# A change to a kernel

A Trainium2 kernel in Tile for eight cores. Each change is traced through the code before it is run; then its result is given, and at the end why.

## The inputs

From the reference program:

~~~python
D_MODEL = 1024
BATCH = 1
SEQ = 1024
DEPTH = 1
PLE_DIM = 256
LN_EPS = 1e-5
DEEPNORM_ALPHA = (2 * DEPTH) ** 0.25
DEEPNORM_BETA = (8 * DEPTH) ** -0.25
GM_CHUNK = 128
GM_GROUPS = 8
GM_WIDTH = D_MODEL
GM_GROUP_DIM = GM_WIDTH // GM_GROUPS
SSD_INNER = 2 * D_MODEL
SSD_HEAD_DIM = 64
SSD_HEADS = SSD_INNER // SSD_HEAD_DIM
SSD_GROUPS = 8
SSD_HEADS_PER_GROUP = SSD_HEADS // SSD_GROUPS
SSD_STATE = 128
SSD_CONV = 4
SSD_CHUNK = 128
SSD_CONV_DIM = SSD_INNER + 2 * SSD_GROUPS * SSD_STATE
PEER_HEADS = 8
PEER_NKEYS = 128
PEER_EXPERTS = PEER_NKEYS * PEER_NKEYS
PEER_DKEY = 256
PEER_HALF = PEER_DKEY // 2
PEER_TOPK = 16
PEER_TOKEN_BLOCK = 128
N_BRANCHES = 2
IN_COLS = 2 * GM_WIDTH + SSD_INNER + SSD_CONV_DIM + SSD_HEADS + N_BRANCHES * D_MODEL
kernel_name = 'hybrid_gmlp_ssd_peer_block'
_first_inputs = setup_float32
_narrow_inputs = setup_float32
~~~

The reference program's inputs, by name, type and shape, before any split over the cores:

~~~text
x: bfloat16 [1, 1024, 1024]
p: bfloat16 [1, 1, 1024, 256]
w_in: bfloat16 [1, 1024, 10272]
b_gate: bfloat16 [1, 2048]
gm_ln_g: bfloat16 [1, 1024]
gm_ln_b: bfloat16 [1, 1024]
gm_w_s: bfloat16 [1, 8, 128, 128]
gm_b_s: bfloat16 [1, 8, 128]
gm_w_out: bfloat16 [1, 1024, 1024]
ssd_conv_w: bfloat16 [1, 4, 4096]
ssd_conv_b: bfloat16 [1, 4096]
ssd_dt_bias: bfloat16 [1, 32]
ssd_a_log: bfloat16 [1, 32]
ssd_d: bfloat16 [1, 32]
ssd_norm_w: bfloat16 [1, 2048]
ssd_w_out: bfloat16 [1, 2048, 1024]
w_o: bfloat16 [1, 1024, 1024]
ln1_g: bfloat16 [1, 1024]
ln1_b: bfloat16 [1, 1024]
peer_w_q: bfloat16 [1, 1024, 2048]
peer_k1: bfloat16 [1, 8, 128, 128]
peer_k2: bfloat16 [1, 8, 128, 128]
peer_u: bfloat16 [1, 16384, 1024]
peer_v: bfloat16 [1, 16384, 1024]
ple_w_proj: bfloat16 [1, 256, 1024]
ple_w_gate: bfloat16 [1, 1024, 1024]
ple_b_gate: bfloat16 [1, 1024]
ln2_g: bfloat16 [1, 1024]
ln2_b: bfloat16 [1, 1024]
~~~

## The kernel

This version passes the check below. Parts that the changes do not touch are left out, as marked.

~~~python
import concourse.bass as bass
from concourse import mybir
BF = mybir.dt.bfloat16
F32 = mybir.dt.float32
I32 = mybir.dt.int32
ALU = mybir.AluOpType
ACT = mybir.ActivationFunctionType
AX = mybir.AxisListType
ALPHA = 2.0 ** 0.25
EPS = 1e-5
DBG = False
_R8 = ("core_a", "core_b", "hbm")
def input_shard_spec():
    return {
        "p": (None, None, _R8, None),
        "b_gate": (None, _R8),
        "gm_ln_g": (None, _R8),
        "gm_ln_b": (None, _R8),
        "gm_w_s": (None, _R8, None, None),
        "gm_b_s": (None, _R8, None),
        "ssd_dt_bias": (None, _R8),
        "ssd_a_log": (None, _R8),
# ... lines 23 to 26 left out
def kernel(tc, ins, outs):
    nc = tc.nc
    v_, s_, g_, t_ = nc.vector, nc.scalar, nc.gpsimd, nc.tensor
    GRP = [list(range(8))]
    out = outs[0]
    def dbg(name, ap):
        if DBG:
            d = nc.dram_tensor("dbg_" + name, list(ap.shape), ap.dtype)
            nc.sync.dma_start(out=d[tuple(slice(None) for _ in ap.shape)], in_=ap)
    pool_cm = tc.sbuf_pool(name="M", bufs=1)
    psA_cm = tc.psum_pool(name="psA", bufs=2)
    psB_cm = tc.psum_pool(name="psB", bufs=4)
    with pool_cm as M, psA_cm as psA, psB_cm as psB:
        KB = 1024
        def T(name, shape, dt, off):
            return M.tile(shape, dt, name=name, offset=off)
        def bank(shape=(128, 512), dt=F32):
            return psB.tile(list(shape), dt, name="bk", tag="bk")
        def bank2(shape=(128, 1024), dt=F32):
            return psA.tile(list(shape), dt, name="mm2", tag="mm2")
        off = [181 * KB]
        def S(name, shape, dt):
            n = 1
            for a in shape[1:]:
                n *= a
            nb = n * (2 if dt == BF else 4)
            nb = (nb + 31) // 32 * 32
            t = T(name, shape, dt, off[0])
            off[0] += nb
            assert off[0] <= 200 * KB, off[0]
            return t
        ident = S("ident", [128, 128], BF)
        iota_b = S("iota_b", [128, 128], BF)
        iota_i = S("iota_i", [128, 128], I32)
# ... lines 61 to 63 left out
        identf = S("identf", [128, 128], F32)
        prm = S("prm", [128, 64], F32)
        hb = S("hb", [128, 12], BF)
        hbf = S("hbf", [128, 16], F32)
        kT = S("kT", [128, 16, 128], BF)
        x1T = S("x1T", [128, 8, 128], BF)
        base = S("base", [128, 1024], F32)
        small = S("small", [128, 64], F32)
        oh = [S("oh%d" % i, [128, 2, 4, 128], BF) for i in range(2)]
        g_.memset(ones[:], 1.0)
        g_.affine_select(out=ident[:], in_=ones[:], pattern=[[1, 128]], compare_op=ALU.is_equal, fill=0.0, base=0, channel_multiplier=-1)
        g_.affine_select(out=maskU[:], in_=ones[:], pattern=[[1, 128]], compare_op=ALU.is_ge, fill=0.0, base=0, channel_multiplier=-1)
        g_.affine_select(out=maskS[:], in_=ones[:], pattern=[[-1, 128]], compare_op=ALU.is_gt, fill=0.0, base=0, channel_multiplier=1)
        xT = T("xT", [128, 8, 1024], BF, 32 * KB)
        win = T("win", [128, 8, 1284], BF, 48 * KB)
        xtok = T("xtok", [128, 8, 1024], BF, 133 * KB)
        x = ins["x"]
        w_in2 = ins["w_in"][0, :, :]
        for i in range(4):
            nc.sync.dma_start(out=xtok[:, 2 * i:2 * i + 2, :], in_=x[0, 256 * i:256 * i + 256, :].rearrange("(c p) d -> p c d", p=128))
        pida = nc.scalar.partition_id()
        def wcol(q, dst0, n, col):
            q.dma_start(out=win[:, :, dst0:dst0 + n], in_=w_in2[:, col].rearrange("(k p) n -> p k n", p=128))
        wcol(nc.scalar, 0, 128, bass.ds(1024 + pida * 128, 128))
# ... lines 88 to 91 left out
        wcol(nc.scalar, 260, 128, bass.ds(6144 + pida * 128, 128))
        pid = nc.sync.partition_id()
        wcol(nc.sync, 388, 256, bass.ds(4096 + pid * 256, 256))
        prow = T("prow", [58, 128], BF, 165 * KB + 8 * KB)
        g_.memset(prow[:], 0.0)
        pidp = nc.gpsimd.partition_id()
        cw = ins["ssd_conv_w"]
        cb = ins["ssd_conv_b"]
        for i, (o, m, n) in enumerate([(3072, 128, 1), (2048, 128, 1), (0, 256, 2)]):
            g_.dma_start(out=prow[2 + i:2 + i + n, :], in_=cb[0, bass.ds(o + pidp * m, 128 * n)].rearrange("(j p) -> j p", p=128))
            for j in range(n):
                g_.dma_start(out=prow[6 + 4 * (i + j):10 + 4 * (i + j), :], in_=cw[0, :, bass.ds(o + 128 * j + pidp * m, 128)])
        nc.sync.dma_start(out=prow[0:2, :], in_=ins["b_gate"][0, :].rearrange("(j p) -> j p", p=128))
        nc.sync.dma_start(out=prow[22:23, :], in_=ins["gm_ln_g"][0:1, :])
        nc.sync.dma_start(out=prow[23:24, :], in_=ins["gm_ln_b"][0:1, :])
        nc.sync.dma_start(out=hb[:, 8:12], in_=ins["ssd_d"][0, :].partition_broadcast(128))
        nc.sync.dma_start(out=prow[26:34, :], in_=ins["ln1_g"][0, :].rearrange("(j p) -> j p", p=128))
        nc.sync.dma_start(out=prow[34:42, :], in_=ins["ln1_b"][0, :].rearrange("(j p) -> j p", p=128))
        nc.sync.dma_start(out=prow[42:58, :], in_=ins["ssd_norm_w"][0, :].rearrange("(j p) -> j p", p=128))
        wcol(nc.sync, 644, 256, bass.ds(2048 + pid * 256, 256))
        wcol(nc.sync, 900, 256, bass.ds(8224 + pid * 256, 256))
        wcol(nc.sync, 1156, 128, bass.ds(pid * 128, 128))
        g_.iota(iota_i[:], pattern=[[1, 128]], base=0, channel_multiplier=0)
        for c in range(8):
            pt = bank((128, 8, 128), BF)
            for k in range(8):
                t_.transpose(pt[:, k, :], in_=xtok[:, c, k * 128:(k + 1) * 128], identity=ident[:])
            if c % 2 == 0:
                v_.tensor_copy(out=xT[:, :, c * 128:(c + 1) * 128], in_=pt[:])
            else:
                s_.copy(out=xT[:, :, c * 128:(c + 1) * 128], in_=pt[:])
        v_.tensor_copy(out=iota_b[:], in_=iota_i[:])
        v_.tensor_copy(out=identf[:], in_=ident[:])
        v_.tensor_copy(out=hbf[:, 0:8], in_=hb[:, 0:8])
        def params():
            pp = bank((128, 58), BF)
            t_.transpose(pp[:], in_=prow[:], identity=ident[0:58, 0:58])
            v_.tensor_copy(out=prm[:, 0:58], in_=pp[:])
            v_.tensor_scalar(out=prm[:, 0:2], in0=prm[:, 0:2], scalar1=0.5, scalar2=None, op0=ALU.mult)
            for hp in range(2):
                for hh in range(2):
                    v_.tensor_copy(out=prm[64 * hh:64 * hh + 64, 24 + hp:25 + hp], in_=hb[64 * hh:64 * hh + 64, 8 + 2 * hp + hh:9 + 2 * hp + hh])
        A0 = 101 * KB
        raw = T("raw", [128, 4, 1028], BF, A0)
        acc = [T("acc%d" % i, [128, 1024], F32, A0 + 8224 + 4096 * i) for i in range(2)]
        cs = T("cs", [128, 4, 1024], BF, A0 + 16416)
        sendA = T("sendA", [128, 8, 3, 128], BF, A0 + 24608)
        B0 = 133 * KB
        eseg = T("eseg", [128, 8, 4, 128], BF, B0)
        eac = T("eac", [128, 8, 4, 128], BF, B0 + 8 * KB)
        xdt = T("xdt", [128, 8, 4, 64], BF, B0 + 16 * KB)
        xdtd = T("xdtd", [128, 8, 4, 64], BF, B0 + 20 * KB)
        zs = T("zs", [128, 2, 1024], BF, B0 + 24 * KB)
        uT = T("uT", [128, 1024], BF, B0 + 28 * KB)
        vg = T("vg", [128, 8, 128], BF, B0 + 30 * KB)
        C0 = 165 * KB
        rhsA = T("rhsA", [128, 32, 128], BF, C0)
        vhat = T("vhat", [128, 8, 128], BF, C0 + 10 * KB)
        Hf = T("Hf", [128, 256], F32, C0 + 12 * KB)
        diagD = T("diagD", [128, 2, 128], BF, C0 + 13 * KB)
        yzt = T("yzt", [128, 2], BF, C0 + 13 * KB + 512)
        sm1 = T("sm1", [128, 8, 8, 4], F32, C0 + 14 * KB)
        wmix = T("wmix", [128, 128], BF, C0 + 15 * KB)
        wmT = T("wmT", [128, 128], BF, C0 + 15 * KB + 256)
        bsb = T("bsb", [128, 128], BF, C0 + 15 * KB + 512)
        strv = T("strv", [16, 8, 128], F32, 200 * KB)
        sso = T("sso", [128, 16, 1024], BF, 69 * KB)
        nc.sync.dma_start(out=wmix[:], in_=ins["gm_w_s"][0, 0, :, :])
        nc.sync.dma_start(out=bsb[:], in_=ins["gm_b_s"][0, 0, :].partition_broadcast(128))
        for i in range(2):
            nc.sync.dma_start_transpose(out=kT[:, 8 * i:8 * i + 8, :].rearrange("p a b -> p (a b)"), in_=ins["peer_k%d" % (i + 1)][0, :, :, :].rearrange("h k d -> (h k) d"))
        UT = T("UT", [128, 8, 2048], BF, 0)
        pu = ins["peer_u"]
        for i in range(4):
            nc.sync.dma_start_transpose(out=UT[:, :, 512 * i:512 * i + 512], in_=pu[0, 512 * i:512 * i + 512, :])
        nc.sync.dma_start(out=sso[:, 0:8, :], in_=ins["ssd_w_out"][0, 0:1024, :].rearrange("(k p) n -> p k n", p=128))
        nc.sync.dma_start(out=sso[:, 8:16, :], in_=ins["ssd_w_out"][0, 1024:2048, :].rearrange("(k p) n -> p k n", p=128))
        dtr = sm1[:, 0]
        vb = []
        for grp in ((0, 1, 2), (3, 4, 5), (6, 7)):
            ps = bank((128, 3, 132))
            for i, c in enumerate(grp):
                for k in range(8):
                    t_.matmul(ps[:, i, :], lhsT=xT[:, k, c * 128:(c + 1) * 128], rhs=win[:, k, 0:132], start=(k == 0), stop=(k == 7))
            n = len(grp)
            c0 = grp[0]
            s_.activation(vg[:, c0:c0 + n, :], ps[:, 0:n, 0:128], ACT.Gelu_apprx_tanh)
            v_.tensor_tensor(out=dtr[:, c0:c0 + n, :], in0=ps[:, 0:n, 128:132], in1=hbf[:, 0:4].unsqueeze(1).to_broadcast([128, n, 4]), op=ALU.add)
        stat = T("stat", [128, 2, 8], F32, 204 * KB)
        v_.reduce_sum(out=stat[:, 0, :], in_=vg[:], axis=AX.X)
        v_.tensor_tensor(out=vhat[:], in0=vg[:], in1=vg[:], op=ALU.mult)
        v_.reduce_sum(out=stat[:, 1, :], in_=vhat[:], axis=AX.X)
        pst = bank((128, 128))
        t_.transpose(pst[0:16, :], in_=stat[:].rearrange("p a b -> p (a b)"), identity=identf[:])
        stT = T("stT", [16, 128], F32, 204 * KB + 64)
        v_.tensor_copy(out=stT[:], in_=pst[0:16, :])
        with tc.collective(replica_groups=GRP, shared_outs=[strv[:]], sems=1) as cc:
            inc = cc.remote_dma_broadcast_einops(strv[:], stT[:], remote_sem=cc.sems[0], repeat="R p f -> S p R f")
            cc.wait_inc(cc.sems[0], 16, acquire=[strv[:]])
        ab, ee, ll = sm1[:, 1], sm1[:, 2], sm1[:, 3]
        dtv, dtd = sm1[:, 4], sm1[:, 5]
# ... lines 193 to 195 left out
        v_.scalar_tensor_tensor(out=ab, in0=dtr, scalar=-1.0, in1=dtr, op0=ALU.mult, op1=ALU.max)
        s_.activation(ee, ab, ACT.Exp, scale=-1.0)
        s_.activation(hbf[:, 8:12], hbf[:, 4:8], ACT.Exp)
        s_.activation(ll, ee, ACT.Ln, bias=1.0)
        v_.scalar_tensor_tensor(out=dtv, in0=dtr, scalar=0.0, in1=ll, op0=ALU.max, op1=ALU.add)
        v_.scalar_tensor_tensor(out=dtA[:], in0=dtv, scalar=-1.0, in1=hbf[:, 8:12].unsqueeze(1).to_broadcast([128, 8, 4]), op0=ALU.mult, op1=ALU.mult)
        v_.tensor_copy(out=dtAb[:], in_=dtA[:])
        dA2 = dtA[:].rearrange("p a b -> p (a b)")
        for i in range(32):
            v_.tensor_scalar(out=rhsA[:, i, :], in0=maskU[:], scalar1=dA2[:, i:i + 1], scalar2=None, op0=ALU.mult)
        psd = bank((128, 2, 32))
        t_.matmul(psd[:, 0, :], lhsT=maskS[:], rhs=dtAb[:].rearrange("p a b -> p (a b)"), start=True, stop=True)
        t_.matmul(psd[:, 1, :], lhsT=ones[:], rhs=dtAb[:].rearrange("p a b -> p (a b)"), start=True, stop=True)
        s_.activation(sm1[:, 6:8].rearrange("p a b c -> p a (b c)"), psd[:], ACT.Exp)
        v_.tensor_tensor(out=dtd, in0=dtv, in1=dst, op=ALU.mult)
        for c in range(8):
            r = rhsA[:, 4 * c:4 * c + 4, :].rearrange("p a b -> p (a b)")
            p1 = bank()
            t_.matmul(p1[:], lhsT=maskS[:], rhs=r, start=True, stop=True)
            s_.activation(eseg[:, c].rearrange("p a b -> p (a b)"), p1[:], ACT.Exp)
            p2 = bank()
            t_.matmul(p2[:], lhsT=ones[:], rhs=r, start=True, stop=True)
            s_.activation(eac[:, c].rearrange("p a b -> p (a b)"), p2[:], ACT.Exp)
        params()
        v_.memset(raw[:, :, 0:3], 0.0)
        for i in range(4):
            ps = bank2()
            for hf in range(2):
                for k in range(8):
                    t_.matmul(ps[:, hf * 512:(hf + 1) * 512], lhsT=win[:, k, 132 + 128 * i:260 + 128 * i], rhs=xT[:, k, hf * 512:(hf + 1) * 512], start=(k == 0), stop=(k == 7))
                s_.copy(out=raw[:, i, 3 + hf * 512:3 + (hf + 1) * 512], in_=ps[:, hf * 512:(hf + 1) * 512])
            a = acc[i % 2]
            cwc = lambda k: prm[:, 6 + 4 * i + k:7 + 4 * i + k]
            v_.tensor_scalar(out=a[:], in0=raw[:, i, 0:1024], scalar1=cwc(0), scalar2=None, op0=ALU.mult)
            for k in range(1, 4):
                v_.scalar_tensor_tensor(out=a[:], in0=raw[:, i, k:k + 1024], scalar=cwc(k), in1=a[:], op0=ALU.mult, op1=ALU.add)
            s_.activation(cs[:, i, :], a[:], ACT.Silu, bias=prm[:, 2 + i:3 + i])
        def zg_pass():
            for j in range(4):
                for hf in range(2):
                    ps = bank()
                    c0 = 644 + 128 * j
                    for k in range(8):
                        t_.matmul(ps[:], lhsT=win[:, k, c0:c0 + 128], rhs=xT[:, k, hf * 512:(hf + 1) * 512], start=(k == 0), stop=(k == 7))
                    if j < 2:
                        s_.activation(zs[:, j, hf * 512:(hf + 1) * 512], ps[:], ACT.Silu)
                    else:
                        s_.activation(sendA[:, 4 * hf:4 * hf + 4, j - 2, :], ps[:].rearrange("p (a b) -> p a b", a=4), ACT.Tanh, scale=0.5, bias=prm[:, j - 2:j - 1])
        Btok = T("Btok", [128, 8, 128], BF, A0)
        cbm = T("cbm", [128, 8, 128], BF, A0 + 2 * KB)
        Hbf = T("Hbf", [128, 8, 256], BF, A0 + 4 * KB)
        sendB = T("sendB", [128, 8, 2, 128], BF, A0 + 8 * KB)
        pb = bank((128, 8, 128), BF)
        for c in range(8):
            t_.transpose(pb[:, c, :], in_=cs[:, 1, c * 128:(c + 1) * 128], identity=ident[:])
        s_.copy(out=Btok[:], in_=pb[:])
# ... lines 252 to 258 left out
        for h2 in range(2):
            px = bank((128, 4, 256), BF)
            for i in range(4):
                for j in range(2):
                    c = 4 * h2 + i
                    t_.transpose(px[:, i, j * 128:(j + 1) * 128], in_=cs[:, 2 + j, c * 128:(c + 1) * 128], identity=ident[:])
            pxv = px[:].rearrange("p a (h q) -> p (a h) q", q=64)
            for dst_t, sc in ((xdt, dtv), (xdtd, dtd)):
                v_.tensor_tensor(out=dst_t[:, 4 * h2:4 * h2 + 4].rearrange("p a h q -> p (a h) q"), in0=pxv,
                                 in1=sc[:, 4 * h2:4 * h2 + 4, :].rearrange("p a h -> p (a h)").unsqueeze(2).to_broadcast([128, 16, 64]), op=ALU.mult)
        for c in range(8):
            v_.tensor_tensor(out=eseg[:, c], in0=eseg[:, c], in1=cbm[:, c, :].unsqueeze(1).to_broadcast([128, 4, 128]), op=ALU.mult)
            v_.tensor_tensor(out=eac[:, c], in0=eac[:, c], in1=cs[:, 0, c * 128:(c + 1) * 128].unsqueeze(1).to_broadcast([128, 4, 128]), op=ALU.mult)
        for c in range(7):
            ps = bank((128, 256))
            t_.matmul(ps[:], lhsT=Btok[:, c, :], rhs=xdtd[:, c].rearrange("p h q -> p (h q)"), start=True, stop=True)
            if c == 0:
                v_.tensor_copy(out=Hf[:], in_=ps[:])
            else:
                for h in range(4):
                    hs = slice(64 * h, 64 * h + 64)
                    v_.scalar_tensor_tensor(out=Hf[:, hs], in0=Hf[:, hs], scalar=dec[:, c, h:h + 1], in1=ps[:, hs], op0=ALU.mult, op1=ALU.add)
            s_.copy(out=Hbf[:, c + 1, :], in_=Hf[:])
        zg_pass()
        for j in range(2):
# ... lines 284 to 289 left out
        for c in range(8):
            for h in range(4):
                o = yT[h // 2][64 * (h % 2):64 * (h % 2) + 64, c * 128:(c + 1) * 128]
                t_.matmul(o, lhsT=xdt[:, c, h, :], rhs=eseg[:, c, h, :], start=False, stop=False)
                if c > 0:
                    t_.matmul(o, lhsT=Hbf[:, c, h * 64:(h + 1) * 64], rhs=eac[:, c, h, :], start=False, stop=(c % 4 == 3))
        for hf in range(2):
            for j in range(2):
                sl = slice(hf * 512, (hf + 1) * 512)
                v_.tensor_tensor(out=sendB[:, 4 * hf:4 * hf + 4, j, :], in0=yT[j][:, sl].rearrange("p (a b) -> p a b", a=4),
                                 in1=zs[:, j, sl].rearrange("p (a b) -> p a b", a=4), op=ALU.mult)
        dbg("sendB", sendB[:])
        for hf in range(2):
            ps = bank()
            for k in range(8):
                t_.matmul(ps[:], lhsT=win[:, k, 1156:1284], rhs=xT[:, k, hf * 512:(hf + 1) * 512], start=(k == 0), stop=(k == 7))
            s_.activation(uT[:, hf * 512:(hf + 1) * 512], ps[:], ACT.Gelu_apprx_tanh)
        pw = bank((128, 128), BF)
        t_.transpose(pw[:], in_=wmix[:], identity=ident[:])
        v_.tensor_tensor(out=wmT[:], in0=pw[:], in1=maskU[:], op=ALU.mult)
        pr = bank((128, 128))
        t_.matmul(pr[:], lhsT=ones[:], rhs=wmT[:], start=True, stop=True)
        c0t = T("c0t", [128, 128], F32, C0 + 8 * KB)
        v_.scalar_tensor_tensor(out=c0t[:], in0=pr[:], scalar=prm[:, 23:24], in1=bsb[:], op0=ALU.mult, op1=ALU.add)
        pss = bank((128, 16))
        for r in range(8):
            t_.matmul(pss[:], lhsT=strv[:, r, :], rhs=identf[0:16, 0:16], start=(r == 0), stop=(r == 7))
        mu, va, rs = small[:, 0:8], small[:, 8:16], small[:, 16:24]
        v_.tensor_scalar(out=small[:, 0:16], in0=pss[:], scalar1=1.0 / 1024, scalar2=None, op0=ALU.mult)
        v_.tensor_tensor(out=rs, in0=mu, in1=mu, op=ALU.mult)
        v_.tensor_tensor(out=va, in0=va, in1=rs, op=ALU.subtract)
        v_.tensor_scalar(out=va, in0=va, scalar1=0.0, scalar2=EPS, op0=ALU.max, op1=ALU.add)
        v_.memset(small[:, 24:32], -0.5)
        g_.tensor_tensor(out=rs, in0=va, in1=small[:, 24:32], op=ALU.pow)
        for c in range(8):
            v_.tensor_scalar(out=vhat[:, c, :], in0=vg[:, c, :], scalar1=mu[:, c:c + 1], scalar2=rs[:, c:c + 1], op0=ALU.subtract, op1=ALU.mult)
        for h2 in range(2):
            ps = bank((128, 4, 128))
            for i in range(4):
                t_.matmul(ps[:, i, :], lhsT=vhat[:, 4 * h2 + i, :], rhs=wmT[:], start=True, stop=True)
            yt = T("mixt%d" % h2, [128, 4, 128], F32, A0 + 12 * KB + 2 * KB * h2)
            v_.scalar_tensor_tensor(out=yt[:], in0=ps[:], scalar=prm[:, 22:23], in1=c0t[:].unsqueeze(1).to_broadcast([128, 4, 128]), op0=ALU.mult, op1=ALU.add)
            v_.tensor_tensor(out=sendA[:, 4 * h2:4 * h2 + 4, 2, :], in0=yt[:], in1=uT[:, h2 * 512:(h2 + 1) * 512].rearrange("p (a b) -> p a b", a=4), op=ALU.mult)
        dbg("sendA", sendA[:])
        recvA = T("recvA", [128, 8, 3, 128], BF, C0)
        recvB = T("recvB", [128, 8, 2, 128], BF, C0 + 6 * KB)
        with tc.collective(replica_groups=GRP, shared_outs=[recvA[:]], sems=1) as cc:
            cc.remote_dma_broadcast_einops(recvA[:].rearrange("p a b c -> p a (b c)"), sendA[:].rearrange("p a b c -> p a (b c)"), remote_sem=cc.sems[0], rearrange="R p S f -> S p R f")
            cc.wait_inc(cc.sems[0], 16, acquire=[recvA[:]])
        with tc.collective(replica_groups=GRP, shared_outs=[recvB[:]], sems=1) as cc:
            cc.remote_dma_broadcast_einops(recvB[:].rearrange("p a b c -> p a (b c)"), sendB[:].rearrange("p a b c -> p a (b c)"), remote_sem=cc.sems[0], rearrange="R p S f -> S p R f")
            cc.wait_inc(cc.sems[0], 16, acquire=[recvB[:]])
        gmo = T("gmo", [128, 8, 1024], BF, 32 * KB)
        wo = T("wo", [128, 8, 1024], BF, 48 * KB)
        nc.sync.dma_start(out=gmo[:], in_=ins["gm_w_out"][0, :, :].rearrange("(k p) n -> p k n", p=128))
        nc.sync.dma_start(out=wo[:], in_=ins["w_o"][0, :, :].rearrange("(k p) n -> p k n", p=128))
        xo = T("xo", [128, 1024], BF, 66 * KB)
        nc.sync.dma_start(out=xo[:], in_=x[0, bass.ds(pid * 128, 128), :])
        wq = T("wq", [128, 8, 2048], BF, B0)
        for k in range(4):
            nc.sync.dma_start(out=wq[:, 2 * k:2 * k + 2, :], in_=ins["peer_w_q"][0, 256 * k:256 * k + 256, :].rearrange("(k p) n -> p k n", p=128))
        yaP = bank2()
        for j in range(8):
            for k in range(8):
                t_.matmul(yaP[:, j * 128:(j + 1) * 128], lhsT=gmo[:, k, j * 128:(j + 1) * 128], rhs=recvA[:, k, 2, :], start=(k == 0), stop=(k == 7))
        m1 = T("m1", [128, 1024], F32, A0 + 16416)
        for hf in range(2):
            v_.scalar_tensor_tensor(out=m1[:, hf * 512:(hf + 1) * 512].rearrange("p (a b) -> p a b", a=2), in0=recvA[:, 2 * hf:2 * hf + 2, 0:2, :].rearrange("p a b c -> p a (b c)"), scalar=1.0,
                                    in1=yaP[:, hf * 512:(hf + 1) * 512].rearrange("p (a b) -> p a b", a=2), op0=ALU.add, op1=ALU.mult)
        sq = T("sq", [128, 16, 128], BF, A0 + 20512)
        rB = recvB[:].rearrange("p a b c -> p (a b) c")
        v_.tensor_tensor(out=sq[:], in0=rB, in1=rB, op=ALU.mult)
        rw = T("rw", [128, 16, 128], BF, C0 + 10 * KB)
        for k in range(16):
            v_.tensor_scalar(out=rw[:, k, :], in0=rB[:, k, :], scalar1=prm[:, 42 + k:43 + k], scalar2=None, op0=ALU.mult)
        pq = bank((128, 128))
        for k in range(16):
            t_.matmul(pq[:], lhsT=ones[:], rhs=sq[:, k, :], start=(k == 0), stop=(k == 15))
        rbc = T("rbc", [128, 128], F32, A0 + 24608)
        v_.tensor_scalar(out=rbc[:], in0=pq[:], scalar1=1.0 / 2048, scalar2=EPS, op0=ALU.mult, op1=ALU.add)
        s_.activation(rbc[:], rbc[:], ACT.Sqrt)
        v_.reciprocal(out=rbc[:], in_=rbc[:])
        m2 = T("m2", [128, 1024], F32, A0 + 25120)
        mT = T("mT", [128, 1024], BF, A0 + 29216)
        for s4 in range(4):
            v_.scalar_tensor_tensor(out=m2[:, s4 * 256:(s4 + 1) * 256].rearrange("p (b c) -> p b c", b=2), in0=recvA[:, 4 + s4, 0:2, :], scalar=1.0,
                                    in1=rbc[:].unsqueeze(1).to_broadcast([128, 2, 128]), op0=ALU.add, op1=ALU.mult)
        ybP = bank2()
# ... lines 378 to 384 left out
        dbg("mT", mT[:])
        def layer_norm_stats(r, so):
            st = small[:, so:so + 12]
            for i in range(2):
                v_.bn_stats(out=small[:, so + 6 * i:so + 6 * i + 6], in_=r[:, i * 512:(i + 1) * 512])
            mv = small[:, so + 12:so + 14]
            v_.bn_aggr(out=mv, in_=st)
            rs1 = small[:, so + 14:so + 15]
            v_.tensor_scalar(out=rs1, in0=small[:, so + 13:so + 14], scalar1=EPS, scalar2=None, op0=ALU.add)
            s_.activation(rs1, rs1, ACT.Sqrt)
            v_.reciprocal(out=rs1, in_=rs1)
            return small[:, so + 12:so + 13], rs1
        woP = bank2()
        for ks, hfs in (((0, 1, 2, 3, 4, 5), (0, 1)), ((6, 7), (0, 1))):
            for hf in hfs:
                for k in ks:
                    t_.matmul(woP[:, hf * 512:(hf + 1) * 512], lhsT=mT[:, k * 128:(k + 1) * 128], rhs=wo[:, k, hf * 512:(hf + 1) * 512], start=(k == 0), stop=(k == 7))
        r1 = T("r1", [128, 1024], F32, A0)
        ax = T("ax", [128, 1024], F32, A0 + 4096)
        xn = T("xn", [128, 1024], BF, A0 + 8192)
        v_.tensor_scalar(out=ax[:], in0=xo[:], scalar1=ALPHA, scalar2=None, op0=ALU.mult)
        for hf in range(2):
            sl = slice(hf * 512, (hf + 1) * 512)
            v_.scalar_tensor_tensor(out=r1[:, sl], in0=woP[:, sl], scalar=0.5, in1=ax[:, sl], op0=ALU.mult, op1=ALU.add)
        mu1, rs1 = layer_norm_stats(r1, 32)
        v_.tensor_scalar(out=xn[:], in0=r1[:], scalar1=mu1, scalar2=rs1, op0=ALU.subtract, op1=ALU.mult)
        pxn = bank((128, 8, 128), BF)
        for j in range(8):
            t_.transpose(pxn[:, j, :], in_=xn[:, j * 128:(j + 1) * 128], identity=ident[:])
        for j in range(8):
            if j % 2 == 0:
                v_.tensor_scalar(out=x1T[:, j, :], in0=pxn[:, j, :], scalar1=prm[:, 26 + j:27 + j], scalar2=prm[:, 34 + j:35 + j], op0=ALU.mult, op1=ALU.add)
            else:
                s_.activation(x1T[:, j, :], pxn[:, j, :], ACT.Identity, scale=prm[:, 26 + j:27 + j], bias=prm[:, 34 + j:35 + j])
        dbg("x1T", x1T[:])
        x1a = T("x1a", [128, 8, 8, 128], BF, 32 * KB)
        with tc.collective(replica_groups=GRP, shared_outs=[x1a[:]], sems=1) as cc:
            cc.remote_dma_broadcast_einops(x1a[:].rearrange("p a b c -> p a (b c)"), x1T[:].rearrange("p b c -> p (b c)"), remote_sem=cc.sems[0], repeat="R p f -> S p R f")
            cc.wait_inc(cc.sems[0], 16, acquire=[x1a[:]])
        lng = T("lng", [128, 1024], BF, 64 * KB)
        lnb = T("lnb", [128, 1024], BF, 66 * KB)
        nc.sync.dma_start(out=lng[:], in_=ins["ln1_g"][0, :].partition_broadcast(128))
        nc.sync.dma_start(out=lnb[:], in_=ins["ln1_b"][0, :].partition_broadcast(128))
        Vt = T("Vt", [128, 16, 1024], BF, 69 * KB)
        for i in range(4):
            nc.sync.dma_start(out=Vt[:, 4 * i:4 * i + 4, :], in_=ins["peer_v"][0, 512 * i:512 * i + 512, :].rearrange("(k p) n -> p k n", p=128))
        wpg = T("wpg", [128, 8, 1024], BF, A0 + 12 * KB)
        wpp = T("wpp", [128, 2, 1024], BF, A0 + 28 * KB)
        nc.sync.dma_start(out=wpg[:], in_=ins["ple_w_gate"][0, :, :].rearrange("(k p) n -> p k n", p=128))
        nc.sync.dma_start(out=wpp[:], in_=ins["ple_w_proj"][0, :, :].rearrange("(k p) n -> p k n", p=128))
        tg = T("tg", [128, 1024], F32, 64 * KB)
        pown = T("pown", [128, 256], BF, 68 * KB)
        pT = T("pT", [128, 2, 128], BF, 68 * KB + 512)
        bg = T("bg", [1, 1024], BF, 205 * KB)
        nc.sync.dma_start(out=pown[:], in_=ins["p"][0, 0, :, :])
        nc.sync.dma_start(out=bg[:], in_=ins["ple_b_gate"][0:1, :])
        g_.tensor_tensor(out=base[:], in0=xn[:], in1=lng[:], op=ALU.mult)
        g_.tensor_tensor(out=base[:], in0=base[:], in1=lnb[:], op=ALU.add)
        g_.tensor_scalar(out=base[:], in0=base[:], scalar1=ALPHA, scalar2=None, op0=ALU.mult)
        def ple():
            ppt = bank((128, 2, 128), BF)
            for j in range(2):
                t_.transpose(ppt[:, j, :], in_=pown[:, j * 128:(j + 1) * 128], identity=ident[:])
            s_.copy(out=pT[:], in_=ppt[:])
            for hf in range(2):
                sl = slice(hf * 512, (hf + 1) * 512)
                ps = bank()
                for k in range(8):
                    t_.matmul(ps[:], lhsT=x1T[:, k, :], rhs=wpg[:, k, sl], start=(k == 0), stop=False)
# ... lines 454 to 480 left out
        NEG = -3.0e38
# ... lines 482 to 485 left out
        NC = 50
# ... lines 487 to 490 left out
        v_.tensor_scalar(out=ti[:, 0], in0=t4[:, :, 0, :].bitcast(I32), scalar1=127, scalar2=7, op0=ALU.bitwise_and, op1=ALU.logical_shift_left)
        v_.tensor_scalar(out=ti[:, 1], in0=t4[:, :, 1, :].bitcast(I32), scalar1=127, scalar2=None, op0=ALU.bitwise_and)
# ... lines 493 to 514 left out
        v_.scalar_tensor_tensor(out=cand[:].bitcast(I32), in0=cand[:].bitcast(I32), scalar=-16384, in1=cidx[:], op0=ALU.bitwise_and, op1=ALU.bitwise_or)
# ... lines 516 to 525 left out
        v_.tensor_scalar(out=idx[:, 0, :], in0=bi, scalar1=7, scalar2=127, op0=ALU.logical_shift_right, op1=ALU.bitwise_and)
        v_.tensor_scalar(out=idx[:, 1, :], in0=bi, scalar1=127, scalar2=None, op0=ALU.bitwise_and)
        v_.tensor_copy(out=hjb[:, 0:2, :], in_=idx[:])
        ex = T("ex", [128, 8, 16], F32, C0 + 10 * KB)
        zz = T("zz", [128, 8], F32, C0 + 10 * KB + 512)
        v_.tensor_tensor(out=ex[:], in0=best[:], in1=best[:, :, 0:1].to_broadcast([128, 8, 16]), op=ALU.subtract)
        s_.activation(ex[:], ex[:], ACT.Exp)
        v_.reduce_sum(out=zz[:], in_=ex[:], axis=AX.X)
        v_.reciprocal(out=zz[:], in_=zz[:])
        v_.tensor_tensor(out=hjb[:, 2, :].rearrange("p (h a) -> p h a", h=8), in0=ex[:], in1=zz[:].unsqueeze(2).to_broadcast([128, 8, 16]), op=ALU.mult)
# ... lines 536 to 539 left out
        v_.tensor_copy(out=hjT[:], in_=pg[:])
        ple()
        NP = 2
        TB = 128 // NP
# ... lines 544 to 559 left out
        H = T("H", [128, 16, 8, 128], BF, A0)
# ... lines 561 to 597 left out
        v_.tensor_scalar(out=r2[:], in0=r2[:], scalar1=mu2, scalar2=rs2, op0=ALU.subtract, op1=ALU.mult)
        v_.tensor_tensor(out=r2[:], in0=r2[:], in1=l2g[:], op=ALU.mult)
        v_.tensor_tensor(out=ob[:], in0=r2[:], in1=l2b[:], op=ALU.add)
# ... lines 601 to 606 left out
~~~

## The check

Each version is built for the chip and then run in the instruction-level simulator with its race detector on. The run must end, and the outputs must be finite and agree with the reference within bounds. A version can fail by a data race, a semaphore race, a deadlock, NaN or inf, wrong values, a read of memory that it has not written, or a refusal by the build. The simulator fills memory that was never written with NaN and refuses most reads of bytes that still belong to an earlier tile. Tile gives a tile its slot at its first write; tiles of one tag take their slots in the order in which the code first writes them, while other ready work may be reordered; a deadlock over slots is found when the kernel is built. The race detector takes semaphore waits and drains, with what follows from them, as order. Queue order serves between TensorE's matmuls and transposes, except in the row-tile case below; on another engine it does not order a compute instruction's write after an earlier compute instruction's read, whatever the distance. It also counts as data races, when nothing orders them, two engines on one PSUM bank and 32-partition quadrant, reads included; two matmuls from different row tiles of one tiling mode into one bank and quadrant; and two Pool instructions in which different Q7 cores both read or both write the same 16 partitions, the cores being counted from each operand's start partition. A wait on an engine's compute instruction covers its earlier compute instructions. Most reads of SBUF or PSUM bytes last written under another tensor's name are refused, padding included.

## Change 1, to the kernel above

~~~diff
--- before.py
+++ after.py
@@ -35,16 +35,18 @@
             nc.sync.dma_start(out=d[tuple(slice(None) for _ in ap.shape)], in_=ap)
     pool_cm = tc.sbuf_pool(name="M", bufs=1)
     psA_cm = tc.psum_pool(name="psA", bufs=2)
-    psB_cm = tc.psum_pool(name="psB", bufs=4)
+    psB_cm = tc.psum_pool(name="psB", bufs=2)
     with pool_cm as M, psA_cm as psA, psB_cm as psB:
         KB = 1024
         def T(name, shape, dt, off):
             return M.tile(shape, dt, name=name, offset=off)
         def bank(shape=(128, 512), dt=F32):
             return psB.tile(list(shape), dt, name="bk", tag="bk")
+        def fbank(shape=(128, 512), dt=F32):
+            return psB.tile(list(shape), dt, name="fl", tag="fl")
         def bank2(shape=(128, 1024), dt=F32):
             return psA.tile(list(shape), dt, name="mm2", tag="mm2")
-        off = [181 * KB]
+        off = [183 * KB]
         def S(name, shape, dt):
             n = 1
             for a in shape[1:]:
@@ -53,7 +55,7 @@
             nb = (nb + 31) // 32 * 32
             t = T(name, shape, dt, off[0])
             off[0] += nb
-            assert off[0] <= 200 * KB, off[0]
+            assert off[0] <= 203 * KB, off[0]
             return t
         ident = S("ident", [128, 128], BF)
         iota_b = S("iota_b", [128, 128], BF)
@@ -76,11 +78,11 @@
         g_.affine_select(out=maskS[:], in_=ones[:], pattern=[[-1, 128]], compare_op=ALU.is_gt, fill=0.0, base=0, channel_multiplier=1)
         xT = T("xT", [128, 8, 1024], BF, 32 * KB)
         win = T("win", [128, 8, 1284], BF, 48 * KB)
-        xtok = T("xtok", [128, 8, 1024], BF, 133 * KB)
+        xtok = T("xtok", [128, 8, 1024], BF, 135 * KB)
         x = ins["x"]
         w_in2 = ins["w_in"][0, :, :]
         for i in range(4):
-            nc.sync.dma_start(out=xtok[:, 2 * i:2 * i + 2, :], in_=x[0, 256 * i:256 * i + 256, :].rearrange("(c p) d -> p c d", p=128))
+            (nc.scalar if i % 2 else nc.sync).dma_start(out=xtok[:, 2 * i:2 * i + 2, :], in_=x[0, 256 * i:256 * i + 256, :].rearrange("(c p) d -> p c d", p=128))
         pida = nc.scalar.partition_id()
         def wcol(q, dst0, n, col):
             q.dma_start(out=win[:, :, dst0:dst0 + n], in_=w_in2[:, col].rearrange("(k p) n -> p k n", p=128))
@@ -92,7 +94,7 @@
         wcol(nc.scalar, 260, 128, bass.ds(6144 + pida * 128, 128))
         pid = nc.sync.partition_id()
         wcol(nc.sync, 388, 256, bass.ds(4096 + pid * 256, 256))
-        prow = T("prow", [58, 128], BF, 165 * KB + 8 * KB)
+        prow = T("prow", [58, 128], BF, 167 * KB + 8 * KB)
         g_.memset(prow[:], 0.0)
         pidp = nc.gpsimd.partition_id()
         cw = ins["ssd_conv_w"]
@@ -113,7 +115,7 @@
         wcol(nc.sync, 1156, 128, bass.ds(pid * 128, 128))
         g_.iota(iota_i[:], pattern=[[1, 128]], base=0, channel_multiplier=0)
         for c in range(8):
-            pt = bank((128, 8, 128), BF)
+            pt = (bank if c % 2 else fbank)((128, 8, 128), BF)
             for k in range(8):
                 t_.transpose(pt[:, k, :], in_=xtok[:, c, k * 128:(k + 1) * 128], identity=ident[:])
             if c % 2 == 0:
@@ -124,19 +126,19 @@
         v_.tensor_copy(out=identf[:], in_=ident[:])
         v_.tensor_copy(out=hbf[:, 0:8], in_=hb[:, 0:8])
         def params():
-            pp = bank((128, 58), BF)
+            pp = fbank((128, 58), BF)
             t_.transpose(pp[:], in_=prow[:], identity=ident[0:58, 0:58])
             v_.tensor_copy(out=prm[:, 0:58], in_=pp[:])
             v_.tensor_scalar(out=prm[:, 0:2], in0=prm[:, 0:2], scalar1=0.5, scalar2=None, op0=ALU.mult)
             for hp in range(2):
                 for hh in range(2):
                     v_.tensor_copy(out=prm[64 * hh:64 * hh + 64, 24 + hp:25 + hp], in_=hb[64 * hh:64 * hh + 64, 8 + 2 * hp + hh:9 + 2 * hp + hh])
-        A0 = 101 * KB
+        A0 = 103 * KB
         raw = T("raw", [128, 4, 1028], BF, A0)
         acc = [T("acc%d" % i, [128, 1024], F32, A0 + 8224 + 4096 * i) for i in range(2)]
         cs = T("cs", [128, 4, 1024], BF, A0 + 16416)
         sendA = T("sendA", [128, 8, 3, 128], BF, A0 + 24608)
-        B0 = 133 * KB
+        B0 = 135 * KB
         eseg = T("eseg", [128, 8, 4, 128], BF, B0)
         eac = T("eac", [128, 8, 4, 128], BF, B0 + 8 * KB)
         xdt = T("xdt", [128, 8, 4, 64], BF, B0 + 16 * KB)
@@ -144,7 +146,7 @@
         zs = T("zs", [128, 2, 1024], BF, B0 + 24 * KB)
         uT = T("uT", [128, 1024], BF, B0 + 28 * KB)
         vg = T("vg", [128, 8, 128], BF, B0 + 30 * KB)
-        C0 = 165 * KB
+        C0 = 167 * KB
         rhsA = T("rhsA", [128, 32, 128], BF, C0)
         vhat = T("vhat", [128, 8, 128], BF, C0 + 10 * KB)
         Hf = T("Hf", [128, 256], F32, C0 + 12 * KB)
@@ -154,8 +156,8 @@
         wmix = T("wmix", [128, 128], BF, C0 + 15 * KB)
         wmT = T("wmT", [128, 128], BF, C0 + 15 * KB + 256)
         bsb = T("bsb", [128, 128], BF, C0 + 15 * KB + 512)
-        strv = T("strv", [16, 8, 128], F32, 200 * KB)
-        sso = T("sso", [128, 16, 1024], BF, 69 * KB)
+        strv = T("strv", [16, 8, 128], F32, 203 * KB)
+        sso = T("sso", [128, 16, 1024], BF, 71 * KB)
         nc.sync.dma_start(out=wmix[:], in_=ins["gm_w_s"][0, 0, :, :])
         nc.sync.dma_start(out=bsb[:], in_=ins["gm_b_s"][0, 0, :].partition_broadcast(128))
         for i in range(2):
@@ -166,6 +168,7 @@
             nc.sync.dma_start_transpose(out=UT[:, :, 512 * i:512 * i + 512], in_=pu[0, 512 * i:512 * i + 512, :])
         nc.sync.dma_start(out=sso[:, 0:8, :], in_=ins["ssd_w_out"][0, 0:1024, :].rearrange("(k p) n -> p k n", p=128))
         nc.sync.dma_start(out=sso[:, 8:16, :], in_=ins["ssd_w_out"][0, 1024:2048, :].rearrange("(k p) n -> p k n", p=128))
+        params()
         dtr = sm1[:, 0]
         vb = []
         for grp in ((0, 1, 2), (3, 4, 5), (6, 7)):
@@ -181,7 +184,7 @@
         v_.reduce_sum(out=stat[:, 0, :], in_=vg[:], axis=AX.X)
         v_.tensor_tensor(out=vhat[:], in0=vg[:], in1=vg[:], op=ALU.mult)
         v_.reduce_sum(out=stat[:, 1, :], in_=vhat[:], axis=AX.X)
-        pst = bank((128, 128))
+        pst = fbank((128, 128))
         t_.transpose(pst[0:16, :], in_=stat[:].rearrange("p a b -> p (a b)"), identity=identf[:])
         stT = T("stT", [16, 128], F32, 204 * KB + 64)
         v_.tensor_copy(out=stT[:], in_=pst[0:16, :])
@@ -203,7 +206,7 @@
         dA2 = dtA[:].rearrange("p a b -> p (a b)")
         for i in range(32):
             v_.tensor_scalar(out=rhsA[:, i, :], in0=maskU[:], scalar1=dA2[:, i:i + 1], scalar2=None, op0=ALU.mult)
-        psd = bank((128, 2, 32))
+        psd = fbank((128, 2, 32))
         t_.matmul(psd[:, 0, :], lhsT=maskS[:], rhs=dtAb[:].rearrange("p a b -> p (a b)"), start=True, stop=True)
         t_.matmul(psd[:, 1, :], lhsT=ones[:], rhs=dtAb[:].rearrange("p a b -> p (a b)"), start=True, stop=True)
         s_.activation(sm1[:, 6:8].rearrange("p a b c -> p a (b c)"), psd[:], ACT.Exp)
@@ -216,7 +219,6 @@
             p2 = bank()
             t_.matmul(p2[:], lhsT=ones[:], rhs=r, start=True, stop=True)
             s_.activation(eac[:, c].rearrange("p a b -> p (a b)"), p2[:], ACT.Exp)
-        params()
         v_.memset(raw[:, :, 0:3], 0.0)
         for i in range(4):
             ps = bank2()
@@ -226,14 +228,15 @@
                 s_.copy(out=raw[:, i, 3 + hf * 512:3 + (hf + 1) * 512], in_=ps[:, hf * 512:(hf + 1) * 512])
             a = acc[i % 2]
             cwc = lambda k: prm[:, 6 + 4 * i + k:7 + 4 * i + k]
-            v_.tensor_scalar(out=a[:], in0=raw[:, i, 0:1024], scalar1=cwc(0), scalar2=None, op0=ALU.mult)
+            ce = v_
+            ce.tensor_scalar(out=a[:], in0=raw[:, i, 0:1024], scalar1=cwc(0), scalar2=None, op0=ALU.mult)
             for k in range(1, 4):
-                v_.scalar_tensor_tensor(out=a[:], in0=raw[:, i, k:k + 1024], scalar=cwc(k), in1=a[:], op0=ALU.mult, op1=ALU.add)
+                ce.scalar_tensor_tensor(out=a[:], in0=raw[:, i, k:k + 1024], scalar=cwc(k), in1=a[:], op0=ALU.mult, op1=ALU.add)
             s_.activation(cs[:, i, :], a[:], ACT.Silu, bias=prm[:, 2 + i:3 + i])
         def zg_pass():
             for j in range(4):
                 for hf in range(2):
-                    ps = bank()
+                    ps = fbank()
                     c0 = 644 + 128 * j
                     for k in range(8):
                         t_.matmul(ps[:], lhsT=win[:, k, c0:c0 + 128], rhs=xT[:, k, hf * 512:(hf + 1) * 512], start=(k == 0), stop=(k == 7))
@@ -268,7 +271,7 @@
                                  in1=sc[:, 4 * h2:4 * h2 + 4, :].rearrange("p a h -> p (a h)").unsqueeze(2).to_broadcast([128, 16, 64]), op=ALU.mult)
         for c in range(8):
             v_.tensor_tensor(out=eseg[:, c], in0=eseg[:, c], in1=cbm[:, c, :].unsqueeze(1).to_broadcast([128, 4, 128]), op=ALU.mult)
-            v_.tensor_tensor(out=eac[:, c], in0=eac[:, c], in1=cs[:, 0, c * 128:(c + 1) * 128].unsqueeze(1).to_broadcast([128, 4, 128]), op=ALU.mult)
+            g_.tensor_tensor(out=eac[:, c], in0=eac[:, c], in1=cs[:, 0, c * 128:(c + 1) * 128].unsqueeze(1).to_broadcast([128, 4, 128]), op=ALU.mult)
         for c in range(7):
             ps = bank((128, 256))
             t_.matmul(ps[:], lhsT=Btok[:, c, :], rhs=xdtd[:, c].rearrange("p h q -> p (h q)"), start=True, stop=True)
@@ -300,18 +303,18 @@
                                  in1=zs[:, j, sl].rearrange("p (a b) -> p a b", a=4), op=ALU.mult)
         dbg("sendB", sendB[:])
         for hf in range(2):
-            ps = bank()
+            ps = fbank()
             for k in range(8):
                 t_.matmul(ps[:], lhsT=win[:, k, 1156:1284], rhs=xT[:, k, hf * 512:(hf + 1) * 512], start=(k == 0), stop=(k == 7))
             s_.activation(uT[:, hf * 512:(hf + 1) * 512], ps[:], ACT.Gelu_apprx_tanh)
-        pw = bank((128, 128), BF)
+        pw = fbank((128, 128), BF)
         t_.transpose(pw[:], in_=wmix[:], identity=ident[:])
         v_.tensor_tensor(out=wmT[:], in0=pw[:], in1=maskU[:], op=ALU.mult)
-        pr = bank((128, 128))
+        pr = fbank((128, 128))
         t_.matmul(pr[:], lhsT=ones[:], rhs=wmT[:], start=True, stop=True)
         c0t = T("c0t", [128, 128], F32, C0 + 8 * KB)
         v_.scalar_tensor_tensor(out=c0t[:], in0=pr[:], scalar=prm[:, 23:24], in1=bsb[:], op0=ALU.mult, op1=ALU.add)
-        pss = bank((128, 16))
+        pss = fbank((128, 16))
         for r in range(8):
             t_.matmul(pss[:], lhsT=strv[:, r, :], rhs=identf[0:16, 0:16], start=(r == 0), stop=(r == 7))
         mu, va, rs = small[:, 0:8], small[:, 8:16], small[:, 16:24]
@@ -324,7 +327,7 @@
         for c in range(8):
             v_.tensor_scalar(out=vhat[:, c, :], in0=vg[:, c, :], scalar1=mu[:, c:c + 1], scalar2=rs[:, c:c + 1], op0=ALU.subtract, op1=ALU.mult)
         for h2 in range(2):
-            ps = bank((128, 4, 128))
+            ps = fbank((128, 4, 128))
             for i in range(4):
                 t_.matmul(ps[:, i, :], lhsT=vhat[:, 4 * h2 + i, :], rhs=wmT[:], start=True, stop=True)
             yt = T("mixt%d" % h2, [128, 4, 128], F32, A0 + 12 * KB + 2 * KB * h2)
@@ -342,11 +345,17 @@
         gmo = T("gmo", [128, 8, 1024], BF, 32 * KB)
         wo = T("wo", [128, 8, 1024], BF, 48 * KB)
         nc.sync.dma_start(out=gmo[:], in_=ins["gm_w_out"][0, :, :].rearrange("(k p) n -> p k n", p=128))
+        def gate(t, src):
+            v_.tensor_copy(out=t, in_=src)
+        gate(wo[0:1, 0, 0:1], recvA[0:1, 0, 0, 0:1])
         nc.sync.dma_start(out=wo[:], in_=ins["w_o"][0, :, :].rearrange("(k p) n -> p k n", p=128))
         xo = T("xo", [128, 1024], BF, 66 * KB)
         nc.sync.dma_start(out=xo[:], in_=x[0, bass.ds(pid * 128, 128), :])
         wq = T("wq", [128, 8, 2048], BF, B0)
+        gate(wq[0:1, 0, 0:1], recvB[0:1, 0, 0, 0:1])
         for k in range(4):
+            if k:
+                gate(wq[0:1, 2 * k, 0:1], recvB[0:1, 0, 0, 0:1])
             nc.sync.dma_start(out=wq[:, 2 * k:2 * k + 2, :], in_=ins["peer_w_q"][0, 256 * k:256 * k + 256, :].rearrange("(k p) n -> p k n", p=128))
         yaP = bank2()
         for j in range(8):
@@ -361,7 +370,10 @@
         v_.tensor_tensor(out=sq[:], in0=rB, in1=rB, op=ALU.mult)
         rw = T("rw", [128, 16, 128], BF, C0 + 10 * KB)
         for k in range(16):
-            v_.tensor_scalar(out=rw[:, k, :], in0=rB[:, k, :], scalar1=prm[:, 42 + k:43 + k], scalar2=None, op0=ALU.mult)
+            if k % 2:
+                v_.tensor_scalar(out=rw[:, k, :], in0=rB[:, k, :], scalar1=prm[:, 42 + k:43 + k], scalar2=None, op0=ALU.mult)
+            else:
+                s_.activation(rw[:, k, :], rB[:, k, :], ACT.Copy, scale=prm[:, 42 + k:43 + k])
         pq = bank((128, 128))
         for k in range(16):
             t_.matmul(pq[:], lhsT=ones[:], rhs=sq[:, k, :], start=(k == 0), stop=(k == 15))
@@ -408,36 +420,41 @@
             v_.scalar_tensor_tensor(out=r1[:, sl], in0=woP[:, sl], scalar=0.5, in1=ax[:, sl], op0=ALU.mult, op1=ALU.add)
         mu1, rs1 = layer_norm_stats(r1, 32)
         v_.tensor_scalar(out=xn[:], in0=r1[:], scalar1=mu1, scalar2=rs1, op0=ALU.subtract, op1=ALU.mult)
-        pxn = bank((128, 8, 128), BF)
-        for j in range(8):
-            t_.transpose(pxn[:, j, :], in_=xn[:, j * 128:(j + 1) * 128], identity=ident[:])
-        for j in range(8):
-            if j % 2 == 0:
-                v_.tensor_scalar(out=x1T[:, j, :], in0=pxn[:, j, :], scalar1=prm[:, 26 + j:27 + j], scalar2=prm[:, 34 + j:35 + j], op0=ALU.mult, op1=ALU.add)
-            else:
-                s_.activation(x1T[:, j, :], pxn[:, j, :], ACT.Identity, scale=prm[:, 26 + j:27 + j], bias=prm[:, 34 + j:35 + j])
+        for hb2 in range(2):
+            pxn = (bank if hb2 else fbank)((128, 4, 128), BF)
+            for i in range(4):
+                j = 4 * hb2 + i
+                t_.transpose(pxn[:, i, :], in_=xn[:, j * 128:(j + 1) * 128], identity=ident[:])
+                if hb2 == 0:
+                    v_.tensor_scalar(out=x1T[:, j, :], in0=pxn[:, i, :], scalar1=prm[:, 26 + j:27 + j], scalar2=prm[:, 34 + j:35 + j], op0=ALU.mult, op1=ALU.add)
+                else:
+                    s_.activation(x1T[:, j, :], pxn[:, i, :], ACT.Identity, scale=prm[:, 26 + j:27 + j], bias=prm[:, 34 + j:35 + j])
         dbg("x1T", x1T[:])
         x1a = T("x1a", [128, 8, 8, 128], BF, 32 * KB)
         with tc.collective(replica_groups=GRP, shared_outs=[x1a[:]], sems=1) as cc:
             cc.remote_dma_broadcast_einops(x1a[:].rearrange("p a b c -> p a (b c)"), x1T[:].rearrange("p b c -> p (b c)"), remote_sem=cc.sems[0], repeat="R p f -> S p R f")
             cc.wait_inc(cc.sems[0], 16, acquire=[x1a[:]])
         lng = T("lng", [128, 1024], BF, 64 * KB)
-        lnb = T("lnb", [128, 1024], BF, 66 * KB)
+        lnb = T("lnb", [128, 1024], BF, 68 * KB + 512)
         nc.sync.dma_start(out=lng[:], in_=ins["ln1_g"][0, :].partition_broadcast(128))
         nc.sync.dma_start(out=lnb[:], in_=ins["ln1_b"][0, :].partition_broadcast(128))
-        Vt = T("Vt", [128, 16, 1024], BF, 69 * KB)
-        for i in range(4):
-            nc.sync.dma_start(out=Vt[:, 4 * i:4 * i + 4, :], in_=ins["peer_v"][0, 512 * i:512 * i + 512, :].rearrange("(k p) n -> p k n", p=128))
         wpg = T("wpg", [128, 8, 1024], BF, A0 + 12 * KB)
         wpp = T("wpp", [128, 2, 1024], BF, A0 + 28 * KB)
-        nc.sync.dma_start(out=wpg[:], in_=ins["ple_w_gate"][0, :, :].rearrange("(k p) n -> p k n", p=128))
-        nc.sync.dma_start(out=wpp[:], in_=ins["ple_w_proj"][0, :, :].rearrange("(k p) n -> p k n", p=128))
         tg = T("tg", [128, 1024], F32, 64 * KB)
-        pown = T("pown", [128, 256], BF, 68 * KB)
-        pT = T("pT", [128, 2, 128], BF, 68 * KB + 512)
-        bg = T("bg", [1, 1024], BF, 205 * KB)
+        pown = T("pown", [128, 256], BF, 205 * KB + 512)
+        pT = T("pT", [128, 2, 128], BF, 206 * KB)
+        bg = T("bg", [1, 1024], BF, 203 * KB + 512)
         nc.sync.dma_start(out=pown[:], in_=ins["p"][0, 0, :, :])
         nc.sync.dma_start(out=bg[:], in_=ins["ple_b_gate"][0:1, :])
+        for k in range(4):
+            gate(wpg[0:1, 2 * k, 0:1], x1a[0:1, 0, 0, 0:1])
+            nc.sync.dma_start(out=wpg[:, 2 * k:2 * k + 2, :], in_=ins["ple_w_gate"][0, 256 * k:256 * k + 256, :].rearrange("(k p) n -> p k n", p=128))
+        gate(wpp[0:1, 0, 0:1], x1a[0:1, 0, 0, 0:1])
+        nc.sync.dma_start(out=wpp[:], in_=ins["ple_w_proj"][0, :, :].rearrange("(k p) n -> p k n", p=128))
+        Vt = T("Vt", [128, 16, 1024], BF, 71 * KB)
+        for i in range(4):
+            gate(Vt[0:1, 4 * i, 0:1], x1a[0:1, 0, 0, 0:1])
+            nc.sync.dma_start(out=Vt[:, 4 * i:4 * i + 4, :], in_=ins["peer_v"][0, 512 * i:512 * i + 512, :].rearrange("(k p) n -> p k n", p=128))
         g_.tensor_tensor(out=base[:], in0=xn[:], in1=lng[:], op=ALU.mult)
         g_.tensor_tensor(out=base[:], in0=base[:], in1=lnb[:], op=ALU.add)
         g_.tensor_scalar(out=base[:], in0=base[:], scalar1=ALPHA, scalar2=None, op0=ALU.mult)
~~~

### Trace

1. Hunks in order.
- psB goes from 4 to 2 buffers. A second tag "fl" arrives through `fbank`. S starts at 183 KB with cap 203 KB.
- xtok moves to 135 KB; its four loads alternate between the sync and scalar queues. prow moves to 175 KB.
- The xT transposes alternate `bank`/`fbank`; `params` uses `fbank`.
- A0, B0, C0 become 103, 135, 167 KB; strv moves from 200 to 203 KB; sso from 69 to 71 KB.
- `params()` moves ahead of the dt/v projection. pst, psd, the zg and u tiles, pw, pr, pss and the mix tiles go to "fl".
- The conv gets the alias `ce = v_`; the eac product goes to `g_`.
- One-element `gate` copies precede the wo, wq, wpg, wpp and Vt loads.
- Half of rw moves to ScalarE.
- pxn splits into two tiles.
- lnb, pown, pT, bg and Vt move; wpg loads in four pieces.

2. PSUM count. psA holds 2 buffers of [128, 1024] F32, 4 KiB each, so 4 banks. psB holds two tags with 2 slots each, one bank per slot: 4 banks. The total is 8, the number of banks the Trainium skill gives. This fits exactly.

3. Can two slots per tag close a cycle? The xT loop takes fl for c=0, bk for c=1, fl for c=2, up to bk for c=7; each tile is drained by a copy before its slot returns, two trips later. p1/p2 in the eseg loop alternate over the two bk slots, and each Exp frees one. zg_pass takes eight fl tiles, each freed by its own activation. pw is read by wmT before pr's matmul reads wmT, and pr and pss have separate readers. No printed tile of these tags needs a third live one.

4. Space for S. Bytes: ident 256, iota_b 256, iota_i 512, identf 512, prm 256, hb 32, hbf 64, kT 4096, x1T 2048, base 4096, small 256, oh 2 x 2048. These sum to 16480. ones, maskU and maskS are declared in omitted lines; at 256 each the sum is 17248. From 183 KB (187392) this ends near 204640, below 203 KB (207872). The assertion holds.

5. Region edges. sso covers 71 to 103 KB and A0 begins at 103 KB. A0, B0 and C0 meet at 135, 167 and 183 KB. win is 8 x 1284 x 2 = 20544 bytes from 49152, ending at 69696, below 71 KB (72704). lnb covers 68.5 to 70.5 KB, also below 71 KB.

6. strv: does it still clear its neighbours? `strv = T("strv", [16, 8, 128], F32, 203 * KB)` takes 8 x 128 x 4 = 4096 bytes per partition: 207872 to 211968, or 203 to 207 KB. Unchanged are `stat = T("stat", [128, 2, 8], F32, 204 * KB)` and `stT = T("stT", [16, 128], F32, 204 * KB + 64)`. stat covers 208896 to 208960 and stT 208960 to 209472. Both lie wholly inside strv. Before the change strv ended at exactly 204 KB, where stat starts, so the old layout had no overlap.

7. Can the three lives be separated in time? stat is written by the two reduce_sums and read by the pst transpose, so it can be gone before strv is written. stT is written from pst, then read here: `cc.remote_dma_broadcast_einops(strv[:], stT[:], remote_sem=cc.sems[0], ...)`. That broadcast is stT's last reader and also the first write of strv. stT is therefore live when strv needs its slot.

8. Following the slot. strv gets its place at its first write, in the collective, and that place contains stT's bytes. It can be taken only once stT is released. stT's release waits for its readers, and its only reader is that same broadcast. The broadcast cannot be ordered until strv has a place. The instruction therefore waits on a release that follows itself. No reordering of other ready work breaks this, since no other instruction stands between. Other overlaps in this file, such as xtok with eseg, have a last reader of the old tile distinct from the new tile's first writer; this pair has not. The build looks for such slot cycles.

9. If the overlap were let through, peers' writes for the eight R rows would land in strv bytes 1088 to 1600 of each partition, R indices 2 and 3, while the local broadcast still reads stT there. That would be an unordered access, but it is reached only past step 8.

10. Moved `params()`. It reads prow at 175 KB, loaded by DMAs on the gpsimd and sync queues. rhsA spans 167 to 175 KB and vhat begins at 177 KB, so prow is not overwritten early. hb[:, 8:12] is loaded above. prm columns 24 and 25 are rewritten after the wide copy on the same engine, with Tile ordering the overlap. The bytes are present under the right names.

11. eac on Pool. Both inputs and the output are SBUF bf16, and Pool may not touch PSUM, which this does not. Each core handles its own 16 partitions in every operand, all starting at partition 0. The product is legal, and Tile gives the matmuls a wait on it.

12. Gates. `gate(wq[0:1, 0, 0:1], recvB[...])` reads recvB after its acquire and writes one element; the following DMA overwrites it, a tracked write after write. Pieces with k > 0 do the same at row 2k, and Vt does it at rows 0, 4, 8, 12. wo is overwritten whole. No gate value survives into a matmul.

13. rw on ScalarE writes even k from rB with a [128, 1] scale, which the Trainium skill allows as a pointer operand. pxn: hb2=0 is read by VectorE and hb2=1 by ScalarE from different banks, and within a tile Tile orders transpose against read. The four transposes do not accumulate.

14. Late tiles: bg covers 203.5 to 205.5 KB, pown 205.5 to 206 KB, pT 206 to 206.5 KB. They reuse strv's range after the pss matmuls and meet each other only at edges. The end stays under about 208 KB. tg over lng waits for the base product, which does not need tg.

15. Weighing. Everything else examined closes in the printed lines. The fault found is strv placed over its own source stT: certain on every schedule and met when slots are assigned. The forecast is a deadlock over slots reported at the build; a read refusal or a race on those bytes is the lesser alternative if the builder treated the overlap differently.

Verdict before the run: it deadlocks (chance of passing: 4 in 100).

### Result

The version deadlocked.

~~~text
concourse.bass_interp.DeadlockException: Deadlock detected!
Tile strv_267 (needed by I-370, InstRemoteDMABroadcastHostgenTriggerAnt from kernel.py::191) is waiting for a slot of tag 'offset=207872 bytes=4096 bufs=1 align_bytes=32' of pool 'M' (bufs=1); live tiles on the bytes of that tag's free slots: stT_367.
Tile gmo_903 (needed by I-905, InstDMACopy from kernel.py::347) is waiting for a slot of tag 'offset=32768 bytes=16384 bufs=1 align_bytes=32' of pool 'M' (bufs=1); all of that tag's slots are held by xT_123.
Tile xo_908 (needed by I-909, InstDMACopy from kernel.py::353) is waiting for a slot of tag 'offset=67584 bytes=2048 bufs=1 align_bytes=32' of pool 'M' (bufs=1); live tiles on the bytes of that tag's free slots: win_124.
Tile lng_1223 (needed by I-1225, InstDMACopy from kernel.py::439) is waiting for a slot of tag 'offset=65536 bytes=2048 bufs=1 align_bytes=32' of pool 'M' (bufs=1); live tiles on the bytes of that tag's free slots: win_124.
If the tiles on a line above must be live at the same time, raise bufs= for their tag or give some of them another tag.
If tiles on the same bytes must be live at the same time, give one of them other bytes, for example with offset= or a larger ring window.
Core 0, ins I-372, InstRemoteDMABroadcastHostgenTriggerAnt from kernel.py::192 deadlocked waiting for instruction I-370, InstRemoteDMABroadcastHostgenTriggerAnt from kernel.py::191 to complete in instruction I-372
Core 0, ins I-373, InstRemoteWaitInc from kernel.py::193 deadlocked waiting for instruction I-372, InstRemoteDMABroadcastHostgenTriggerAnt from kernel.py::192 to complete in instruction I-373
Core 0, ins I-373, InstRemoteWaitInc from kernel.py::193 deadlocked waiting for instruction I-370, InstRemoteDMABroadcastHostgenTriggerAnt from kernel.py::191 to start in instruction I-373
[cut]
~~~

## Trying a fix

Step 8 found it: strv_267 (offset 207872, 4096 bytes) waits for stT_367, which I-370 itself must read. Moving stat and stT onto Hf's later bytes, and strv to 205056, separates them and clears small left-out tiles likely placed above stT.

~~~diff
--- before.py
+++ after.py
@@ -157,5 +157,5 @@
         wmT = T("wmT", [128, 128], BF, C0 + 15 * KB + 256)
         bsb = T("bsb", [128, 128], BF, C0 + 15 * KB + 512)
-        strv = T("strv", [16, 8, 128], F32, 203 * KB)
+        strv = T("strv", [16, 8, 128], F32, 200 * KB + 256)
         sso = T("sso", [128, 16, 1024], BF, 71 * KB)
         nc.sync.dma_start(out=wmix[:], in_=ins["gm_w_s"][0, 0, :, :])
@@ -181,5 +181,5 @@
             s_.activation(vg[:, c0:c0 + n, :], ps[:, 0:n, 0:128], ACT.Gelu_apprx_tanh)
             v_.tensor_tensor(out=dtr[:, c0:c0 + n, :], in0=ps[:, 0:n, 128:132], in1=hbf[:, 0:4].unsqueeze(1).to_broadcast([128, n, 4]), op=ALU.add)
-        stat = T("stat", [128, 2, 8], F32, 204 * KB)
+        stat = T("stat", [128, 2, 8], F32, C0 + 12 * KB)
         v_.reduce_sum(out=stat[:, 0, :], in_=vg[:], axis=AX.X)
         v_.tensor_tensor(out=vhat[:], in0=vg[:], in1=vg[:], op=ALU.mult)
@@ -187,5 +187,5 @@
         pst = fbank((128, 128))
         t_.transpose(pst[0:16, :], in_=stat[:].rearrange("p a b -> p (a b)"), identity=identf[:])
-        stT = T("stT", [16, 128], F32, 204 * KB + 64)
+        stT = T("stT", [16, 128], F32, C0 + 12 * KB + 64)
         v_.tensor_copy(out=stT[:], in_=pst[0:16, :])
         with tc.collective(replica_groups=GRP, shared_outs=[strv[:]], sems=1) as cc:
~~~

strv now covers 205056 to 209152, above the likely end of S at 204640. stat and stT take 576 bytes that Hf first writes later, so Hf waits for the broadcast's read and no wait returns to it. bg still reuses part of strv after pss. The remaining risk is a hidden fault in the gates, the two-slot tags or left-out tiles on the moved ranges, which the first deadlock kept from showing. Chance of passing: 73 in 100.

The patched version passed the check.

The pass confirms that the three moved lines together remove the slot cycle and that this check finds no further fault; the patched version was not run on a chip. It cures the fault. "which I-370 itself must read" is false: I-370 is the collective's opening at line 191, and I-372 reads stT. Moving strv guessed at left-out tiles and was not tested alone. Hf now waits for the broadcast's read. The 203 KB cap no longer guards strv's start at 205056.

## Why change 1 failed

The deciding rule, from the stated check and the deadlock message, is that a tile takes its slot at its first need and cannot while a live tile holds the bytes. Before the change strv at `200 * KB` ended at 204 KB, exactly where stat begins. The build stops while the instructions are being ordered, so no program exists and nothing reaches a chip.

The trace in hindsight. The forecast was right. Steps 6 to 8 decided it. Steps 7 and 8 are wrong in one detail: the slot is first needed by the collective's opening line and not by the broadcast, so two instructions form the cycle, and "waits on a release that follows itself" and "no other instruction stands between" do not hold. Step 9's bytes hold: with 512 bytes per R row they touch rows 2 (1024 to 1536) and 3 (1536 to 2048), and of the eight rows only those two meet stT. Step 3 is false in "two trips later": each tag is used on every second trip and has two slots, so a slot returns four trips later, which leaves its conclusion standing. Step 4 rested partly on left-out lines: the mask sizes were assumed, and the patched version keeps the cap at 203 KB, so its pass does not confirm the sum near 204640. That the added gates and the Pool product are sound rests on the simulator pass of the patched version alone.

To carry over. When a tile at a hand-set offset moves, add its end in bytes and check it against every other hand-set offset, above all the source tile of the collective that first writes it. An overlap makes no slot cycle where no use of the old tile is the instruction that first needs the new tile or waits for it, directly or through others.
